# A change to a kernel

A Trainium2 kernel in raw Bass. Each change is traced through the code before it is run; then its result is given, and at the end why.

## The inputs

From the reference program:

~~~python
D_MODEL = 1024
BATCH = 1
SEQ = 256
DEPTH = 4
N_MIXERS = 3
ROPE_THETA = 500000.0
EPS = 1e-6
Q_BLOCK = 128
MASK_VALUE = -1e30
A_HEADS = 8
A_HEAD_DIM = D_MODEL // A_HEADS // 2
A_V_DIM = 2 * A_HEAD_DIM
A_ROT = A_HEAD_DIM // 4
B_HEADS = 16
B_Q_RANK = 384
B_KV_RANK = 256
B_NOPE = 64
B_ROPE = 32
B_V = 64
C_GROUPS = ((128, 1), (512, 4), (2048, 16))
C_HEADS = 16
C_HEAD_DIM = 64
C_ROT = C_HEAD_DIM // 4
C_BLOCK = 64
FFN_DIM = -(-8 * D_MODEL // (3 * 256)) * 256
N_A = (DEPTH + 2) // 3
N_B = (DEPTH + 1) // 3
N_C = DEPTH // 3
DEPTH_2 = 2
POOL_GROUPS = 4
POOL_GROUP_DIM = 64
POOL_WINDOWS = (2, 4, 8, 16)
D_POOL = POOL_GROUPS * POOL_GROUP_DIM
D_CONV = 256
CONV_WIDTH = 31
N_HEADS = 8
N_KV_HEADS = 2
HEAD_DIM = 64
D_ATTN = N_HEADS * HEAD_DIM
D_KV = N_KV_HEADS * HEAD_DIM
IDX_HEADS = 8
IDX_DIM = 64
TOPK_MAX = 256
ROPE_THETA_2 = 10000.0
N_BRANCH = 3
D_IN = sum(IN_SIZES)
D_FF = 2816
FFN_CONV_WIDTH = 3
LN_EPS = 1e-5
DEEPNORM_ALPHA = (2 * DEPTH_2) ** 0.25
def setup_inputs(seed=0):
    out = dict(first_inputs(seed))
    for name, value in second_inputs(seed + 1).items():
        if name != "x":
            out[name + "_2"] = value
    return out
def setup_inputs(seed=0):
    import zlib
    import numpy as np
    out = dict(_drawn_inputs(seed))
    spreads = {}
    factors = {'final_norm': 2.731,
     'a_subln': 2.762,
     'b_q_norm': 8.0,
     'b_kv_norm': 7.553,
     'b_in_2': 5.649,
     'conv_dw_b_2': 8.0,
     'conv_ln_g_2': 8.0,
     'conv_ln_b_2': 21.382,
     'ffn_dw_b_2': 6.285,
     'pool_scale_2': 4.004}
    for name, (base, spread) in spreads.items():
        noise = np.random.default_rng([zlib.crc32(name.encode()), seed]).standard_normal(out[name].shape)
        drawn = base * np.exp(spread * noise) if base else spread * noise
        out[name] = jnp.asarray(drawn.astype(out[name].dtype))
    for name, factor in factors.items():
        out[name] = (out[name] * factor).astype(out[name].dtype)
    return out
~~~

## The kernel

This version passes the check below. Parts that the changes do not touch are left out, as marked.

~~~python
import math
from contextlib import ExitStack
import numpy as np
import concourse.bass as bass
from concourse import mybir
F32 = mybir.dt.float32
F32R = mybir.dt.float32r
I32 = mybir.dt.int32
ALU = mybir.AluOpType
ACT = mybir.ActivationFunctionType
AX = mybir.AxisListType
P = 128
T = 256
NT = T // P
D = 1024
KT = D // P
# ... lines 17 to 24 left out
HD = 64
# ... lines 26 to 37 left out
SWAP_16 = [*range(16, 32), *range(16)]
# ... lines 39 to 58 left out
B_FIRST, B_WO = 6, 20
# ... lines 60 to 108 left out
        self.bank, self.free, self.done, self.step_done, self.step_free = bank, free, 0, 0, 0
class Unit:
    def __init__(self, index, loads, span=0, step_done=0):
        self.index, self.loads, self.slot = index, loads, index % SLOTS
# ... lines 113 to 117 left out
def build(nc, t, stages=99):
    with ExitStack() as ctx:
# ... lines 120 to 127 left out
        hT = sb("hT", [P, KT, T])
# ... lines 129 to 131 left out
        sq = sb("sq", [P, KT, T])
        pres = sb("pres", [P, 6 * T])
        rots = sb("rots", [P, 4 * T])
        tab = sb("tab", [P, 6, T])
# ... lines 136 to 158 left out
        with ExitStack() as area:
            Q = sb("Q", [P, 6144], where=area)
            K = sb("K", [P, 6144], where=area)
            V = sb("V", [P, 6144], where=area)
# ... lines 163 to 200 left out
        pre = [pres[:, 2 * T * i:2 * T * (i + 1)] for i in range(3)]
# ... lines 202 to 216 left out
        rawB = V[:, 4608:4608 + 3 * T].rearrange("p (m n) -> p m n", n=T)
        latB = hT[:, 0:2, :]
        tabB = hT[:, 4:6, :]
        kr = hT[:, 6, :]
# ... lines 221 to 280 left out
        gains_landed = {"sq": sem("gains_landed_sq"), "Z": sem("gains_landed_z")}
# ... lines 282 to 287 left out
        kr_ready = sem("kr_ready")
# ... lines 289 to 292 left out
        lat_squares = sem("lat_squares")
        lat_vars = sem("lat_vars")
        lat_std = sem("lat_std")
        lat_ready = sem("lat_ready")
# ... lines 297 to 405 left out
        def _(pe):
# ... lines 407 to 417 left out
            def close(ins, *what):
                n_done[0] += 1
                ins.then_inc(pe_done, 1)
                for w in what:
                    w.done = n_done[0]
# ... lines 423 to 437 left out
            def parts(u, width):
                return view(width)(w_hi[u.slot]), view(width)(w_lo[u.slot])
# ... lines 440 to 444 left out
            def tiles(outs, w, cols, src, k=KT, gate=None, halved=False):
                for j in range(k):
                    if halved and j == k // 2:
                        pe.wait_ge(lo_ready, 1)
                    if gate is not None:
                        pe.wait_ge(h_ready, gate + j + 1)
                    s = [x[:, j, :] for x in src]
                    for m, (o, c) in enumerate(zip(outs, cols)):
                        mm = product(o, [x[:, j, c:c + P] for x in w], s, j == 0 and m == 0, j == k - 1)
                return mm
            def halves(bank):
                return [banks[bank][:, 0:T], banks[bank][:, T:2 * T]]
# ... lines 457 to 507 left out
            def norm_sums():
# ... lines 509 to 513 left out
            def norm_spread():
# ... lines 515 to 610 left out
            def first_by_tokens(u, gate, at):
                w, held = parts(u, 256), []
                for tt in range(NT):
# ... lines 614 to 616 left out
                    for n, k in enumerate(SPLIT_TILES):
                        if n % 2 == 0:
                            pe.wait_ge(h_ready, gate + (KT * tt + n) // 2 + 1)
# ... lines 620 to 668 left out
            def wo(name, l, tag, bank0, src_items=None, src=h, between=None):
                base = None if src_items else count(h_ready, 4) - 4
                def ready(n, i):
# ... lines 672 to 681 left out
            def ffn(name_up, name_down, l, tag, in_tokens=None):
                gate = count(h_ready, KT) - KT
# ... lines 684 to 728 left out
                def ready(n, i):
# ... lines 730 to 736 left out
            def attn_a(i):
                l = i // 3
                gate = count(h_ready, KT) - KT
# ... lines 740 to 772 left out
                def turn_back(pair):
                    pe.wait_ge(head_scaled, count(head_scaled))
                    if pair and A_OUT_BANK[pair - 1] == A_OUT_BANK[pair]:
                        pe.wait_ge(h_ready, gate + KT + pair)
# ... lines 777 to 781 left out
                def between(t):
# ... lines 783 to 790 left out
                    if t == A_WO:
                        pe.wait_ge(h_ready, gate + KT + 2)
                for n, (kind, pair) in enumerate(A_UNITS):
                    u = next_unit(block_loads("a_w_qkv", l, 1024 * "qkv".index(kind) + 256 * pair))
                    w = parts(u, 256)
                    x = open_item(n % 2)
                    x.pre = n % 3
                    if n == 0:
                        close(tiles(halves(x.bank), w, (0, P), h, gate=gate, halved=i == 0), x, u)
                    for half in range(2):
                        if kind == "v":
                            mm = token_major(halves(x.bank)[half], w, slice(0, 256), half)
                        elif n:
                            mm = tiles([halves(x.bank)[half]], w, (half * P,), h)
                        if half and n:
                            close(mm, x, u)
                        if (n, half) == (1, 1):
                            norm_sums()
                        if (n, half) == (2, 0):
                            norm_spread()
# ... lines 811 to 818 left out
            def attn_b(i):
                gate = count(h_ready, KT) - KT
                rot0 = count(rot_ready, 8) - 8
                us, raw_items, xs = [], [], []
# ... lines 823 to 859 left out
                def between(t):
                    if t == B_STATS:
                        pe.wait_ge(lat_squares, count(lat_squares, 3))
                        stat.append(open_item(4, released=False))
                        stats(4, 0, sq, range(3))
                        close(stats(4, 2, sq, range(3, 5)), stat[0])
# ... lines 866 to 869 left out
                        close(spread(7, T, 2, rs_heads), stat[1])
                    if t in B_SCORES_AT:
                        scores(B_SCORES_AT[t])
                    for hd, bank in B_TURN_AT.get(t, ()):
                        turn(hd, bank)
                    if t in B_VALUES_AT:
                        values(B_VALUES_AT[t])
                wa = rows_of("b_w_a", 0)
                for n in range(3):
                    if n < 2:
                        u = next_unit(block_loads("b_w_a", 0, 256 * n))
                    else:
# ... lines 882 to 890 stand in the diff
                wq = rows_of("b_w_qb", 0)
                lat = (lat_hi, lat_lo)
                slot = B_FIRST
                lat0 = count(lat_ready, 5) - 5
                def next_item():
                    x = open_item(len(xs) % 3)
                    xs.append(x)
                    return x
                for kind, n in B_UNITS:
                    if kind == "q":
                        u = next_unit([(lambda s, z=z: s[:, 0:1152].rearrange("p (k n) -> p k n", n=384)[:, :, 192 * z:192 * z + 192],
                                        wq[:, :, n * 384 + 192 * z:n * 384 + 192 * z + 192]) for z in range(2)])
                        w = [x[:, 0:1152].rearrange("p (k n) -> p k n", n=384) for x in (w_hi[u.slot], w_lo[u.slot])]
                        pe.wait_ge(lat_ready, lat0 + 3)
                        for m in range(2):
                            x = next_item()
                            x.pre = 2 * n + m
# ... lines 908 to 914 left out
                            between(slot)
                            slot += 1
                    else:
                        u = next_unit(deep_loads("b_w_kvb", 0, 0, n * 1024))
                        w = parts(u, 1024)
                        pe.wait_ge(lat_ready, lat0 + 5)
                        for m in range(4):
                            x = next_item()
                            for hh in range(2):
                                col = (2 * m + hh) * P
                                for j in range(2):
                                    mm = product(halves(x.bank)[hh], [y[:, j, col:col + P] for y in w],
# ... lines 927 to 929 left out
                            if m % 2:
                                between(slot)
                                slot += 1
# ... lines 933 to 943 left out
                        between(slot)
                        slot += 1
                    us.append(u)
                for name, what in (("units", us), ("raw", raw_items), ("q", q_items), ("k", k_items), ("v", v_items), ("S", S),
# ... lines 948 to 955 left out
            def attn_c(i):
                gate = count(h_ready, KT) - KT
                rot0 = count(rot_ready, 8 * C_GROUPS) - 8 * C_GROUPS
                us, xs, vs = [], [], {}
                S, TT, O = {}, {}, []
# ... lines 961 to 1038 left out
            def mix(l):
                gate = count(h_ready, KT) - KT
# ... lines 1041 to 1234 left out
        def _(sp):
            sp.dma_start(xrows, t["x"][0].rearrange("(t p) n -> p t n", p=P)).then_inc(x_landed, 16)
            def load(u, loads):
                for dst, src in loads:
                    sp.dma_start(dst(raw[u.slot]), src).then_inc(landed[u.slot], 16)
# ... lines 1240 to 1247 left out
            while n < len(units):
                u = units[n]
                if n == SLOTS:
# ... lines 1251 to 1255 left out
                    for (a, b, col) in ((0, P, Z_V), (P, P + 8, Z_WI)):
                        sp.dma_start(brow[0:1, :, a:b], t["b_in_2"][:, col:col + b - a].unsqueeze(0)).then_inc(consts_landed, 16)
# ... lines 1258 to 1291 left out
        def _(pool):
# ... lines 1293 to 1301 left out
            def split_hidden():
                def step(j, at, n, i=None):
                    k = tiles_before + n + 1
                    pool.wait_ge(product_ready, k if i is None else i * 3 + k)
                    gp.tensor_copy(hid_hi[:, at], hT[:, j, :]).then_inc(hid_step, 1)
# ... lines 1307 to 1316 left out
            def add_squares():
                pool.wait_ge(squares_ready, added[0])
                pool.wait_ge(h_ready, added[1])
                gp.tensor_tensor(sq[:, 0:4, :], sq[:, 0:4, :], sq[:, 4:8, :], ALU.add).then_inc(squares_added, 1)
                pool.wait_ge(squares_added, added[2] + 1)
                gp.tensor_tensor(sq[:, 0:2, :], sq[:, 0:2, :], sq[:, 2:4, :], ALU.add).then_inc(squares_added, 1)
                added[2] += 2
            for kind, arg in phases():
# ... lines 1325 to 1333 left out
                if kind == "B":
                    seen_b += 1
                    pool.wait_ge(kr_ready, seen_b)
                    gp.tensor_copy(kT[64:96, 0:B_HEADS, :],
                                   kr[64:96, :].unsqueeze(1).to_broadcast([32, B_HEADS, T])).then_inc(kr_spread, 1)
# ... lines 1339 to 1373 left out
        def _(act):
            tally = {}
            fn = nc.scalar.activation
# ... lines 1377 to 1381 left out
            def freed(x):
                act.wait_ge(bank_free[x.bank], x.free)
            def free(ins, x):
                ins.then_inc(bank_free[x.bank], 1)
            def round_unit(slot, nth, i=None, step=0):
                act.wait_ge(landed[slot], 32 * nth if i is None else i * (32 * step) + 32 * nth)
                nc.scalar.copy(w_hi[slot][:], raw[slot][:]).then_inc(hi_ready, 1)
# ... lines 1389 to 1396 left out
            def refill(u, i=None):
                if i is None and u.index + SLOTS >= total[0]:
                    return
                done(u, i)
                round_unit(u.slot, u.index // SLOTS + 2, i, u.span // SLOTS)
# ... lines 1402 to 1426 left out
            def second():
                act.wait_ge(angles_ready, 2)
                fn(tabd[:, 1, :], red, ACT.Sin)
                fn(tabd[:, 0, :], scr, ACT.Sin, scale=-1.0, bias=eps[:, 2:3]).then_inc(sines_ready, 1)
            def rms(source, at, ordered):
                freed(items["start"][1])
                for j, x in enumerate(source):
                    freed(x)
                    for k in (2 * j, 2 * j + 1):
                        fn(ordered(h_hi[:, k, :], False), ordered(xT[:, k, :], True), ACT.Identity,
# ... lines 1437 to 1441 left out
                for j in range(4):
                    s = slice(2 * j, 2 * j + 2)
                    fn(ordered(sq[:, s, :], False), ordered(xT[:, s, :], True), ACT.Square).then_inc(squares_ready, 1)
                if late:
                    refill(late.pop())
                else:
                    round_unit(2, 1)
            def norm_deviation():
                deviation(items[norm[0]][0], ((0, 2, D),))
            def whole_deviation(x, n, e, out):
                done(x)
                free(fn(out, banks[x.bank][:, 0:T], ACT.Sqrt, scale=1.0 / n, bias=eps[:, e:e + 1]), x)
            def deviation(s, spans, e=0):
                done(s)
                for a, b, n in spans:
                    ins = fn(std[:, a:b], banks[s.bank][:, a:b], ACT.Sqrt, scale=1.0 / n, bias=eps[:, e:e + 1])
                free(ins, s)
            norm = [None]
            def pair_of(x):
                return banks[x.bank][:].rearrange("p (m n) -> p m n", m=2)
            def attn_a(i):
# ... lines 1463 to 1467 left out
                def evict(n):
# ... lines 1469 to 1471 left out
                    if kind == "v":
                        for tt in range(NT):
                            ins = fn(vA[:, tt, 256 * pair:256 * pair + 256], pair_of(x)[:, tt, :], ACT.Identity,
                                     scale=rs[:, tt:tt + 1], bias=eps[:, 3:4])
                        free(ins, x)
                    else:
                        before = [r for r, m in enumerate(rotations) if m < n and xs[m].pre == x.pre]
                        if before:
                            act.wait_ge(rot_ready, rotated + before[-1] + 1)
                        free(fn(pre[x.pre][:], banks[x.bank][:], ACT.Copy, scale=HD ** -0.5 if kind == "q" else 1.0), x)
                for t_ in range(A_WO + 8):
                    n, half = t_ // 2, t_ % 2
                    if t_ == 3:
                        norm_deviation()
# ... lines 1486 to 1495 left out
                    if t_ in A_SCORES_AT:
                        hd = A_SCORES_AT[t_]
                        for z, s in enumerate(S[hd]):
                            act.wait_ge(negmax_ready, count(negmax_ready))
                            for tt in range(NT):
                                k = 2 * z + tt
                                ins = fn(expoA[hd % 4][:, k * T:(k + 1) * T], banks[s.bank][:, tt * T:(tt + 1) * T], ACT.Exp,
# ... lines 1503 to 1505 left out
                    if t_ in A_SUMS_AT:
# ... lines 1507 to 1510 left out
                        fn(sq[:, 4:6, :], pair_of(O[g]), ACT.Square).then_inc(head_squares, 1)
                    if t_ in A_NORM_AT:
# ... lines 1513 to 1515 left out
                        fn(std_heads[:, c], std_heads[:, c], ACT.Sqrt, scale=1.0 / P, bias=eps[:, 0:1]).then_inc(head_std, 1)
                    if t_ in A_OUT_AT:
# ... lines 1518 to 1520 left out
                        fn(o_hi[:, 2 * g:2 * g + 2, :], pair_of(b), ACT.Identity, scale=subg[:, l:l + 1],
                           bias=eps[:, 3:4]).then_inc(hi_part, 1)
                    if half and n < len(A_UNITS):
                        refill(us[n])
                    elif half and n < len(A_UNITS) + 3:
                        refill(wo_units[n - len(A_UNITS)])
                late.append(wo_units[3])
            def attn_b(i):
                us, raw_items, q, k, v, S, TT, O, stat = (items[i, name] for name in ("units", "raw", "q", "k", "v", "S", "T", "O",
                                                                                     "stat"))
                wo_units = items[(i, "wo"), "units"][0]
                gain = ROW["b_q_norm"]
                rotated = count(rot_ready, 8) - 8
                def high_part(n, m):
                    j = gain + 2 * n + m
                    fn(lat_hi[:, 2 * n + m, :], pair_of(raw_items[n])[:, m, :], ACT.Identity, scale=pcol[:, j:j + 1],
# ... lines 1537 to 1546 stand in the diff
                high_part(1, 0)
                refill(us[1])
                done(raw_items[2])
                fn(sq[:, 4, :], pair_of(raw_items[2])[:, 0, :], ACT.Square).then_inc(lat_squares, 1)
                free(nc.scalar.copy(rawB[:, 1:3, :], pair_of(raw_items[2])), raw_items[2])
                refill(us[2])
                act.wait_ge(lat_vars, 1)
                fn(std_heads[:, 0:4], std_heads[:, 0:4], ACT.Sqrt, bias=eps[:, 0:1]).then_inc(lat_std, 1)
                count(rs_ready, 2)
                slot = B_FIRST
                def softmax(t_):
                    for hd, bank in B_TURN_AT.get(t_, ()):
                        if hd >= 4:
                            act.wait_ge(pe_done, TT[hd - 4].used)
                        done(TT[hd])
                        free(nc.scalar.copy(expoBT[hd % 4], banks[bank][:]), TT[hd])
                    if t_ in B_SCORES_AT:
                        pair = B_SCORES_AT[t_]
                        for e, s in enumerate(S[pair]):
                            hd = 2 * pair + e
                            act.wait_ge(negmax_ready, count(negmax_ready))
                            for tt in range(NT):
                                ins = fn(expoB[hd % 8][:, tt * T:(tt + 1) * T], banks[s.bank][:, tt * T:(tt + 1) * T], ACT.Exp,
                                         bias=negmax[hd % 4][:, tt:tt + 1], accum_out=esum[hd % 4][:, tt:tt + 1])
                            free(ins, s)
                    if t_ in B_VALUES_AT and B_VALUES_AT[t_] % 2:
                        g = B_VALUES_AT[t_] // 2
                        done(O[g])
                        nc.scalar.copy(h_hi[:, 2 * g:2 * g + 2, :], pair_of(O[g])).then_inc(hi_part, 1)
# ... lines 1576 to 1579 left out
                for n, (kind, m) in enumerate(B_UNITS):
                    if kind == "q":
                        for z in (2 * m, 2 * m + 1):
                            x = q[z]
                            done(x)
                            if z == 2:
                                act.wait_ge(kr_ready, 1)
                            if z >= 3:
                                act.wait_ge(rot_ready, rotated + z - 2)
                            free(fn(pre[z % 3][0:96, :], banks[x.bank][0:96, :], ACT.Copy,
# ... lines 1590 to 1594 left out
                            softmax(slot)
                            slot += 1
                            if z % 2:
                                refill(us[3 + n])
                    else:
                        for z in range(4 * m, 4 * m + 4):
                            evict_k(z)
                            if z % 2:
                                softmax(slot)
                                slot += 1
# ... lines 1605 to 1609 left out
                        softmax(slot)
                        slot += 1
                for t_ in range(B_WO, B_WO + 8):
                    softmax(t_)
# ... lines 1614 to 1616 left out
            def attn_c(i):
                us, xs = items[i, "units"], items[i, "x"]
                S, TT, O = items[i, "S"], items[i, "T"], items[i, "O"]
# ... lines 1620 to 1623 left out
                def evict(n):
# ... lines 1625 to 1627 left out
                    if kind == "v":
                        for tt in range(NT):
                            ins = fn(vC[:, quad % 2, tt, g, :], pair_of(x)[:, tt, :], ACT.Identity,
                                     scale=rs[:, tt:tt + 1], bias=eps[:, 3:4])
                        free(ins, x)
                    else:
                        before = [r for r, m in enumerate(rotations) if m < n and xs[m].pre == x.pre]
                        if before:
                            act.wait_ge(rot_ready, rotated + before[-1] + 1)
                        free(fn(pre[x.pre][:], banks[x.bank][:], ACT.Copy, scale=-HD ** -0.5 if kind == "q" else 1.0), x)
                for n in range(len(C_UNITS) + 4):
                    for half in range(2):
                        t_ = 2 * n + half
                        if t_ == 4:
                            norm_deviation()
# ... lines 1643 to 1653 left out
                        if t_ - 1 in C_SCORES_AT:
                            pair, tt = C_SCORES_AT[t_ - 1]
                            for e in range(2):
                                hd = 2 * pair + e
                                freed(S[pair, tt][e])
# ... lines 1659 to 1661 left out
                        if t_ in C_VALUES_AT and C_VALUES_AT[t_] % 2:
# ... lines 1663 to 1665 left out
                            nc.scalar.copy(out, pair_of(O[g]).rearrange("p m (c u) -> p m c u", c=4)).then_inc(hi_part, 1)
# ... lines 1667 to 1674 left out
            def ffn(tag, before):
                head, body, tail = items[tag, "up"]
                def step(j, n, u, x, i=None):
# ... lines 1678 to 1680 left out
                    fn(pre[j][:, 0:T], pre[j][:, 0:T], ACT.Silu).then_inc(gate_ready, 1)
# ... lines 1682 to 1694 left out
            def ln(tag, source, last):
# ... lines 1696 to 1715 left out
                def round_rows(tt):
                    for at, j in enumerate(SPLIT_TILES[::2]):
# ... lines 1718 to 1721 left out
                        else:
                            act.wait_ge(h_ready, items["gate", k] + 4 * tt + at - 1)
# ... lines 1724 to 1748 left out
            def mix(l):
# ... lines 1750 to 1758 left out
                def evict(kind):
# ... lines 1760 to 1771 left out
                    elif kind in M_TURNED:
# ... lines 1773 to 1775 left out
                        offset(lambda m: pre[x.pre][:, m * T:(m + 1) * T], x, (B_KI, B_QI, B_QI + 2, B_K, B_Q, B_Q + 2)[k],
                               tiles=2 if k else 1, scale=-HD ** -0.5 if kind in ("q0", "q1") else 1.0)
# ... lines 1778 to 1781 left out
                for t_ in range(2 * len(M_UNITS)):
# ... lines 1783 to 1792 left out
                    if M_CLN_AT.get(t_) == 1:
                        act.wait_ge(centred, count(centred))
                        fn(sq[:, 0:2, :], conv_y[:], ACT.Square).then_inc(squares_ready, 1)
# ... lines 1796 to 1805 left out
                    if M_VALUES_AT.get(t_, 0) % 2:
                        g = M_VALUES_AT[t_] // 2
                        done(O[g])
                        nc.scalar.copy(attn_hi[:, 2 * g:2 * g + 2, :], pair_of(O[g])).then_inc(hi_part, 1)
# ... lines 1810 to 1825 left out
                    if t_ == 43:
                        fn(gates[:, 8:16, :], gates[:, 8:16, :], ACT.Sigmoid).then_inc(gates_ready, 1)
                    if t_ == 44:
                        fn(gates[:, 16:22, :], gates[:, 16:22, :], ACT.Sigmoid).then_inc(gates_ready, 1)
                def round_part(m):
                    act.wait_ge(to_split, count(to_split))
                    nc.scalar.copy(h_hi[:, 2 * m:2 * m + 2, :], hT[:, 2 * m:2 * m + 2, :]).then_inc(hi_part, 1)
# ... lines 1833 to 1839 left out
            def ffn2(tag, l, before):
                head, body, tail = items[tag, "up"]
                w, b = ROW["ffn_dw_w_2"] + l * FCW * 44 + 2 * 44, ROW["ffn_dw_b_2"] + l * 44
                def step(n, j, u, x, i=None):
# ... lines 1844 to 1854 left out
                    fn(pre[j][:, 0:T], pre[j][:, 0:T], ACT.Silu).then_inc(gate_ready, 1)
# ... lines 1856 to 1865 left out
            for kind, arg in phases():
                if kind == "lambda":
                    act.wait_ge(lam_sums, 1)
                    fn(lame[:], lams[:], ACT.Exp).then_inc(lam_exps, 1)
# ... lines 1870 to 1888 left out
        def _(dve):
# ... lines 1890 to 1898 left out
            def freed(x, i=None):
                dve.wait_ge(bank_free[x.bank], x.free if i is None else i * x.step_free + x.free)
            def free(ins, x):
                ins.then_inc(bank_free[x.bank], 1)
            def link(ins, behind=0):
                steps[0] += 1
                ins.then_inc(dve_step, 1)
                if steps[0] > behind:
                    dve.wait_ge(dve_step, steps[0] - behind)
            def rest(slot, nth, i=None, step=0):
                dve.wait_ge(hi_ready, nth if i is None else i * step + nth)
                v_.tensor_tensor(w_lo[slot][:], raw[slot][:], w_hi[slot][:].bitcast(F32), ALU.subtract).then_inc(lo_ready, 1)
# ... lines 1911 to 1918 left out
            def add_squares():
                n = count(squares_added, 2) - 1
                dve.wait_ge(squares_ready, count(squares_ready, 4))
                v_.tensor_tensor(sq[:, 0:4, :], sq[:, 0:4, :], sq[:, 4:8, :], ALU.add).then_inc(squares_added, 1)
                dve.wait_ge(squares_added, n)
                v_.tensor_tensor(sq[:, 0:2, :], sq[:, 0:2, :], sq[:, 2:4, :], ALU.add).then_inc(squares_added, 1)
            def refill(u, i=None):
                if i is None and u.index + SLOTS >= total[0]:
                    return
                rest(u.slot, u.index + SLOTS + 1, i, u.span)
# ... lines 1929 to 1966 left out
            def lambdas():
                dve.wait_ge(lam_landed, 16 * 8)
                for n in range(2):
                    ins = v_.tensor_tensor(lamp[:, 2 * n:2 * n + 2, :], lamv[:, 4 * n:4 * n + 2, :],
# ... lines 1971 to 2050 left out
            def spread_out(dst, table=None):
                b = items[norm[0]][1]
                done(b)
                r = banks[b.bank][:, 0:T]
                if table is None:
                    free(v_.tensor_copy(dst, r), b)
                else:
                    free(v_.tensor_tensor(dst, table, r.unsqueeze(1).to_broadcast([P, 2, T]), ALU.mult), b)
                freed(b)
# ... lines 2060 to 2070 left out
            def rotate(n, x, r, dst, cos, sin, i=None, lo=0, hi=P, tiles=2, ready=rot_ready):
# ... lines 2072 to 2082 left out
                v_.tensor_tensor(dst, dst, r3, ALU.add).then_inc(ready, 1)
            def swap_rotate(x, dst, cos, sin, swap, lo=0, hi=P, tiles=2, ready=rot_ready):
                w = tiles * T
                freed(x)
                shape = [hi - lo, tiles, T]
                def wide(tb):
                    return tb[lo:hi, :].unsqueeze(1).to_broadcast(shape)
                swaps[0] += 1
                p, r = pre[x.pre][lo:hi, 0:w], rot[swaps[0] % 2][lo:hi, 0:w]
                p3, r3 = (a.rearrange("p (m n) -> p m n", m=tiles) for a in (p, r))
                v_.stream_shuffle(r, p, swap).then_inc(swapped, 1)
                v_.tensor_tensor(dst, p3, wide(cos), ALU.mult)
                dve.wait_ge(swapped, 2 * swaps[0] - 1)
                v_.tensor_tensor(r3, r3, wide(sin), ALU.mult).then_inc(swapped, 1)
                dve.wait_ge(swapped, 2 * swaps[0])
                v_.tensor_tensor(dst, dst, r3, ALU.add).then_inc(ready, 1)
            swaps = [0]
            def attn_a(i):
# ... lines 2101 to 2108 left out
                def difference(hd):
                    e = expoA[hd % 4]
                    rec = [erec[(2 * hd + z) % 4] for z in range(2)]
                    for z in range(2):
                        freed(S[hd][z])
                        link(v_.reciprocal(rec[z][:], esum[(2 * hd + z) % 4][:]))
                    link(v_.tensor_scalar(rec[1][:], rec[1][:], neglam[:, l:l + 1], None, ALU.mult))
# ... lines 2116 to 2118 left out
                    link(ins)
                    for tt in range(NT):
                        e0, e1 = e[:, tt * T:(tt + 1) * T], e[:, 512 + tt * T:512 + (tt + 1) * T]
                        ins = v_.scalar_tensor_tensor(e0, e1, rec[1][:, tt:tt + 1], e0, ALU.mult, ALU.add)
                    ins.then_inc(probs_ready, 1)
                def sums(g):
                    dve.wait_ge(head_squares, count(head_squares))
                    v_.tensor_reduce(std_heads[:, 4 * g:4 * g + 4], sq[:, 4:6, :].rearrange("p m (t n) -> p (m t) n", t=NT), AX.X,
                                     ALU.add).then_inc(head_sums, 1)
                def scale_out(g):
                    o = O[g]
                    b = banks[o.bank][:].rearrange("p (m n) -> p m n", n=P)
                    v_.tensor_tensor(scaled.rearrange("p (m n) -> p m n", n=P), b,
                                     rs_heads[:, 4 * g:4 * g + 4].unsqueeze(2).to_broadcast([P, 4, P]),
                                     ALU.mult).then_inc(head_scaled, 1)
                def split(g):
                    b = items[i, "out"][g]
                    dve.wait_ge(hi_part, count(hi_part))
                    hi, lo = o_hi[:, 2 * g:2 * g + 2, :], oA_lo[:, 2 * g:2 * g + 2, :]
                    v_.scalar_tensor_tensor(lo, banks[b.bank][:].rearrange("p (m n) -> p m n", m=2), subg[:, l:l + 1],
                                            hi.bitcast(F32), ALU.mult, ALU.subtract).then_inc(h_ready, 1)
                for t_ in range(A_WO + 8):
# ... lines 2141 to 2145 left out
                    if half == 0 and n:
                        if n == 2:
                            deviations()
                            spread_out(hT[:, 0:2, :], tab[:, 0:2, :])
                        for r in (0, 1) if n == 2 else (n - 1,):
                            if n > 1 and r < len(A_UNITS) and A_UNITS[r][0] != "v":
                                kind, pair = A_UNITS[r]
                                m = 2 * pair + (KT if kind == "k" else 0)
                                swap_rotate(xs[r], qT[:, m:m + 2, :], hT[:, 0, :], hT[:, 1, :], SWAP_8)
                    if t_ in A_SUMS_AT:
                        sums(A_SUMS_AT[t_])
                    if t_ in A_NORM_AT:
# ... lines 2158 to 2160 left out
                        link(v_.reciprocal(rs_heads[:, c], std_heads[:, c]))
# ... lines 2162 to 2170 left out
            def attn_b(i):
                us, raw_items, q, S, O, stat = (items[i, name] for name in ("units", "raw", "q", "S", "O", "stat"))
                wo_units = items[(i, "wo"), "units"][0]
                gain = ROW["b_q_norm"]
                def low_part(n, m, x):
                    j = 2 * n + m
                    if m == 0:
                        dve.wait_ge(hi_part, count(hi_part, 2 - n))
                    ins = v_.scalar_tensor_tensor(lat_lo[:, j, :], banks[x.bank][:, m * T:(m + 1) * T], pcol[:, gain + j:gain + j + 1],
                                                  lat_hi[:, j, :].bitcast(F32), ALU.mult, ALU.subtract)
                    ins.then_inc(lat_ready, 1)
# ... lines 2182 to 2186 left out
                def normalise(pair):
                    for e, s in enumerate(S[pair]):
                        hd = 2 * pair + e
                        freed(s)
                        link(v_.reciprocal(erec[hd % 4][:], esum[hd % 4][:]))
                        for tt in range(NT):
                            p = expoB[hd % 8][:, tt * T:(tt + 1) * T]
                            ins = v_.tensor_scalar(p, p, erec[hd % 4][:, tt:tt + 1], None, ALU.mult)
                        ins.then_inc(probs_ready, 1)
                def split(g):
                    dve.wait_ge(hi_part, count(hi_part))
                    free(v_.tensor_tensor(h_lo[:, 2 * g:2 * g + 2, :], banks[5][:].rearrange("p (m n) -> p m n", m=2),
# ... lines 2199 to 2210 stand in the diff
                v_.scalar_tensor_tensor(std_heads[:, 2:4], banks[s.bank][:, 2:4], 1.0 / B_KVR, rs_heads[:, 4:6], ALU.mult,
                                        ALU.mult).then_inc(lat_vars, 1)
                dve.wait_ge(lat_std, 1)
# ... lines 2214 to 2219 stand in the diff
                                            banks[b.bank][:, T:2 * T], ALU.mult, ALU.mult).then_inc(to_split, 1)
                free(v_.tensor_tensor(tabB, tab[:, 2:4, :], banks[b.bank][:, 0:T].unsqueeze(1).to_broadcast([P, 2, T]), ALU.mult), b)
                for j in (3, 4):
# ... lines 2223 to 2236 stand in the diff
                    if t_ in B_SCALE_AT:
# ... lines 2238 to 2258 stand in the diff
                source[:] = items[i, "wo"], None
            def attn_c(i):
                us, xs = items[i, "units"], items[i, "x"]
                S, TT, O = items[i, "S"], items[i, "T"], items[i, "O"]
                wo_units = items[(i, "wo"), "units"][0]
                def mask_scores(pair, tt):
                    for e, s in enumerate(S[pair, tt]):
                        hd = 2 * pair + e
                        if tt == 0 and hd >= 4:
                            for it in TT[hd - 4]:
                                done(it)
                        done(s)
# ... lines 2271 to 2273 left out
                def scale(hd):
                    link(v_.reciprocal(erec[hd % 4][:], esum[hd % 4][:]))
# ... lines 2276 to 2279 left out
                for n in range(len(C_UNITS) + 4):
                    for half in range(2):
                        t_ = 2 * n + half
                        if half == 0 and n:
# ... lines 2284 to 2286 left out
                            if n == 3:
                                spread_out(hT[:, 0:2, :], tab[:, 4:6, :])
                            for r in (0, 1, 2) if n == 3 else (n - 1,):
                                if n > 2 and r < len(C_UNITS) and C_UNITS[r][1] != "v":
                                    quad, kind, g = C_UNITS[r]
                                    dst = (qC if kind == "q" else kC)[:, quad % 2, g, :, :]
                                    swap_rotate(xs[r], dst, hT[:, 0, :], hT[:, 1, :], SWAP_8)
                        if t_ in C_SCORES_AT:
                            if t_ == min(C_SCORES_AT):
                                dve.wait_ge(cmask_landed, 16)
                                link(v_.tensor_scalar(cmask, cmask, -1.0, None, ALU.mult))
# ... lines 2298 to 2303 left out
                        if t_ in C_VALUES_AT and C_VALUES_AT[t_] % 2:
                            g = C_VALUES_AT[t_] // 2
                            dve.wait_ge(hi_part, count(hi_part))
                            hi, lo = (x[:, 2 * g:2 * g + 2, :].rearrange("p m (u c) -> p m c u", c=4) for x in (o_hi, o_lo))
                            src = banks[O[g].bank][:].rearrange("p (m c u) -> p m c u", m=2, c=4)
                            free(v_.tensor_tensor(lo, src, hi.bitcast(F32), ALU.subtract), O[g])
                late.append(wo_units[3])
                source[:] = items[i, "wo"], None
            def ffn(tag, before):
                head, body, tail = items[tag, "up"]
                g0 = count(gate_ready, FT) - FT
                def step(j, n, u, x, i=None):
                    done(x, i)
                    free(v_.tensor_tensor(pre[j].rearrange("p (m n) -> p m n", m=2),
                                          banks[x.bank][:].rearrange("p (m n) -> p m n", m=2),
                                          hT[:, 4, :].unsqueeze(1).to_broadcast([P, 2, T]), ALU.mult), x)
# ... lines 2320 to 2325 left out
                    v_.tensor_tensor(hT[:, j, :], pre[j][:, T:2 * T], pre[j][:, 0:T], ALU.mult).then_inc(product_ready, 1)
                refill(head[0][0])
                deviations()
                spread_out(hT[:, 4, :])
# ... lines 2330 to 2339 left out
            def ln(tag, last):
# ... lines 2341 to 2343 left out
                if folded:
                    where = "sq"
                    dve.wait_ge(gains_landed["sq"], 48)
# ... lines 2347 to 2349 left out
                else:
                    where = "sq"
                    dve.wait_ge(gains_landed["sq"], 48 + 16 * n)
                def scale_rows(tt):
# ... lines 2354 to 2358 left out
                    else:
                        xs = add_tokens(2 * tt), add_tokens(2 * tt + 1)
                        freed(xs[1])
# ... lines 2362 to 2406 left out
            def mix(l):
# ... lines 2408 to 2451 left out
                def convolve():
                    dve.wait_ge(glu_ready, l + 1)
                    cw, cb = ROW["conv_dw_w_2"] + l * CONV_W * 2, ROW["conv_dw_b_2"] + 2 * l
                    for j in range(CONV_W):
                        for m in range(2):
# ... lines 2457 to 2460 left out
                            else:
                                ins = v_.scalar_tensor_tensor(y, hh, wj, y, ALU.mult, ALU.add)
# ... lines 2463 to 2520 left out
                def merge(kind, m):
# ... lines 2522 to 2529 left out
                    if kind != "pool_out":
                        freed(x)
                        ins = v_.tensor_tensor(dst, dst, tmp, ALU.add)
# ... lines 2533 to 2536 left out
                def split(m):
                    dve.wait_ge(hi_part, count(hi_part))
                    s = slice(2 * m, 2 * m + 2)
                    v_.tensor_tensor(h_lo[:, s, :], hT[:, s, :], h_hi[:, s, :].bitcast(F32), ALU.subtract).then_inc(h_ready, 1)
# ... lines 2541 to 2599 left out
            def ffn2(tag, l, before):
# ... lines 2601 to 2605 left out
                def step(n, j, u, x, i=None):
# ... lines 2607 to 2617 left out
                    for m, tile in ((0, 0), (1, 22)):
# ... lines 2619 to 2621 left out
                        ins = v_.scalar_tensor_tensor(o[:, 2:], b[:, :T - 2], col(w + tile + n), o[:, 2:], ALU.mult, ALU.add)
                    free(ins, x)
                    refill(u, i)
                def make(j, n, i):
# ... lines 2626 to 2629 left out
                    v_.tensor_tensor(hT[:, j, :], pre[j][:, 0:T], pre[j][:, T:2 * T], ALU.mult).then_inc(product_ready, 1)
# ... lines 2631 to 2674 left out
def constants():
# ... lines 2676 to 2699 left out
    tab = np.stack([ca, sa, cb, sb_, ca[:, order], sa[:, order]], 1)
# ... lines 2701 to 2732 left out
~~~

## The check

Each version is built for the chip and then run in the instruction-level simulator with its race detector on. The run must end, and the outputs must be finite and agree with the reference within bounds. A version can fail by a data race, a semaphore race, a deadlock, NaN or inf, wrong values, a read of memory that it has not written, or a refusal by the build. The simulator fills memory that was never written with NaN and refuses most reads of bytes that still belong to an earlier tile.

## Change 1, to the kernel above

~~~diff
--- before.py
+++ after.py
@@ -882,9 +882,12 @@
                         u = next_unit([(lambda s: view(256)(s)[:, :, 0:P], wa[:, :, 512:640]),
                                        (lambda s: view(256)(s)[:, :, 192:224], wa[:, :, 640:672])])
                     raw_items.append(open_item(n, released=n == 2))
-                    close(tiles(halves(n), parts(u, 256), (0, P), h, gate=gate if n == 0 else None), raw_items[n], u)
-                    if n < 2:
-                        (norm_sums, norm_spread)[n]()
+                    if n == 0:
+                        close(tiles(halves(n), parts(u, 256), (0, P), h, gate=gate), raw_items[n], u)
+                    else:
+                        tiles([halves(n)[0]], parts(u, 256), (0,), h)
+                        (norm_sums, norm_spread)[n - 1]()
+                        close(tiles([halves(n)[1]], parts(u, 256), (P,), h), raw_items[n], u)
                     us.append(u)
                 probs0 = count(probs_ready, B_HEADS) - B_HEADS
                 q_items, k_items, v_items = [], [], []
@@ -1537,10 +1540,10 @@
                        bias=eps[:, 3:4]).then_inc(hi_part, 1)
                 done(raw_items[0])
                 high_part(0, 0)
+                high_part(0, 1)
+                refill(us[0])
                 norm_deviation()
                 fn(sq[:, 0:2, :], pair_of(raw_items[0]), ACT.Square).then_inc(lat_squares, 1)
-                high_part(0, 1)
-                refill(us[0])
                 done(raw_items[1])
                 fn(sq[:, 2:4, :], pair_of(raw_items[1]), ACT.Square).then_inc(lat_squares, 1)
                 nc.scalar.copy(rawB[:, 0, :], pair_of(raw_items[1])[:, 1, :])
@@ -2199,12 +2202,17 @@
                                           h_hi[:, 2 * g:2 * g + 2, :].bitcast(F32), ALU.subtract), O[g])
                 for m in range(2):
                     low_part(0, m, raw_items[0])
+                refill(us[0])
                 deviations()
-                refill(us[0])
-                spread_out(hT[:, 7, :])
                 link(v_.tensor_tensor(rs_heads[:, 4:6], rs[:, 0:2], rs[:, 0:2], ALU.mult))
                 low_part(1, 0, raw_items[1])
                 refill(us[1])
+                spread_out(hT[:, 7, :])
+                freed(raw_items[2])
+                raw_items[2].pre = 2
+                link(v_.tensor_tensor(pre[2][64:96, 0:T], rawB[64:96, 2, :], hT[64:96, 7, :], ALU.mult))
+                swap_rotate(raw_items[2], kr[64:96, :].unsqueeze(1), tab[:, 2, :], tab[:, 3, :], SWAP_16, lo=64, hi=96, tiles=1,
+                            ready=kr_ready)
                 s, b = stat
                 done(s)
                 v_.scalar_tensor_tensor(std_heads[:, 0:2], banks[s.bank][:, 0:2], 1.0 / B_QR, rs_heads[:, 4:6], ALU.mult, ALU.mult)
@@ -2214,6 +2222,7 @@
                 link(v_.reciprocal(rs_heads[:, 0:4], std_heads[:, 0:4]))
                 v_.tensor_tensor(rs_heads[:, 0:4].rearrange("p (z n) -> p z n", z=2), rs_heads[:, 0:4].rearrange("p (z n) -> p z n", z=2),
                                  rs[:, 0:2].unsqueeze(1).to_broadcast([P, 2, 2]), ALU.mult).then_inc(rs_ready, 1)
+                refill(us[2])
                 done(b)
                 for j in (0, 1):
                     v_.scalar_tensor_tensor(latB[:, j, :], rawB[:, j, :], pcol[:, gain + 3 + j:gain + 4 + j],
@@ -2223,14 +2232,9 @@
                     dve.wait_ge(hi_part, count(hi_part))
                     v_.tensor_tensor(lat_lo[:, j, :], latB[:, j - 3, :], lat_hi[:, j, :].bitcast(F32),
                                      ALU.subtract).then_inc(lat_ready, 1)
-                freed(raw_items[2])
-                raw_items[2].pre = 2
-                link(v_.tensor_tensor(pre[2][64:96, 0:T], rawB[64:96, 2, :], hT[64:96, 7, :], ALU.mult))
-                swap_rotate(raw_items[2], kr[64:96, :].unsqueeze(1), tab[:, 2, :], tab[:, 3, :], SWAP_16, lo=64, hi=96, tiles=1,
-                            ready=kr_ready)
                 freed(b)
-                refill(us[2])
                 slot = B_FIRST
+                waiting = []
                 def softmax(t_):
                     if t_ in B_SCORES_AT:
                         maxima(B_SCORES_AT[t_])
@@ -2238,21 +2242,24 @@
                         normalise(B_SCALE_AT[t_])
                     if t_ in B_VALUES_AT and B_VALUES_AT[t_] % 2:
                         split(B_VALUES_AT[t_] // 2)
+                def softmax_and_refill(t_):
+                    softmax(t_)
+                    if waiting:
+                        refill(waiting.pop())
                 for n, (kind, m) in enumerate(B_UNITS):
                     if kind == "q":
                         for z in (2 * m, 2 * m + 1):
-                            softmax(slot)
+                            softmax_and_refill(slot)
                             slot += 1
                             q[z].pre = z % 3
                             swap_rotate(q[z], qT[0:96, 2 * z:2 * z + 2, :], tabB[:, 0, :], tabB[:, 1, :], SWAP_16, hi=96)
-                        refill(us[3 + n])
                     else:
                         for z in range(3):
-                            softmax(slot)
+                            softmax_and_refill(slot)
                             slot += 1
-                        refill(us[3 + n])
+                    waiting.append(us[3 + n])
                 for t_ in range(B_WO, B_WO + 8):
-                    softmax(t_)
+                    softmax_and_refill(t_)
                     if t_ % 2 and t_ < B_WO + 6:
                         refill(wo_units[(t_ - B_WO) // 2])
                 late.append(wo_units[3])
~~~

### Trace

1. The hunks, in order.
 - PE, `attn_b`: unit 0 keeps one two-half `tiles` call. Units 1 and 2 are split into halves, with `norm_sums` between the halves of unit 1 and `norm_spread` between the halves of unit 2. Banks 0, 1, 2 and `pe_done`.
 - ACT: `high_part(0, 1)` and `refill(us[0])` move ahead of `norm_deviation()` and of the `Square` of raw item 0. Bank 0, `hi_part`, `hi_ready`, `sq[:, 0:2]`, `lat_squares`.
 - DVE: `refill(us[0])` goes before `deviations()`; `spread_out(hT[:, 7, :])` goes after `refill(us[1])`; the `kr` rotation moves up from after the latent split. `hT[:, 6:8]`, `pre[2]`, `rot`, `kr_ready`.
 - DVE: `refill(us[2])` goes before `done(b)`.
 - DVE: the old `kr` block and old refill are removed; `waiting = []` is added.
 - DVE: unit refills are delayed by one softmax slot through `softmax_and_refill`.

2. PE split, accumulation bits. For unit 1 the first call is `tiles([halves(n)[0]], ..., (0,), h)` and the second takes `halves(n)[1]` at column P. In each, `j == 0 and m == 0` marks a start, so the second half's start clears the written-bits of the whole 2 KiB bank. Does that damage columns 0..255? The first half has run all eight `j` by then, and a start clears bits and leaves data outside its output alone. No later matmul of that item adds to the first half, so its sums stay. `close` is on the second half, and matmuls complete in program order, so `done(raw_items[1])` covers both halves.

3. PE split, the gate. Unit 0 passes `gate=gate` and waits `h_ready` up to `gate + 8`; units 1 and 2 follow on the same queue, so `h` is complete for them. `(norm_sums, norm_spread)[n - 1]()` gives 0 for n=1 and 1 for n=2. The banks used inside these two functions are on left-out lines, so whether `open_item(2)` ahead of `norm_spread` matters cannot be read from print.

4. ACT hunk, deadlock side. After the change ACT runs `done(raw_items[0])`, both high parts, `refill(us[0])`, then `norm_deviation()`, which waits for `norm_sums`. `norm_sums` is reached by PE after the first half of unit 1, and unit 1 does not depend on the refill of unit 0's slot. DVE likewise does its `refill(us[0])`, waiting only on `hi_ready`, before `deviations()`. The ACT and DVE refill orders agree: us[0], us[1], us[2]. No cycle is found.

5. ACT hunk, `sq`. `norm_sums` reads `sq`, and `fn(sq[:, 0:2, :], ...)` overwrites it. The Square still comes after `norm_deviation()`, whose `done(s)` waits for those matmuls, so that overwrite remains ordered.

6. ACT hunk, bank 0. Which engines read bank 0 and when?
 - DVE: `low_part(0, 0, raw_items[0])` does `dve.wait_ge(hi_part, count(hi_part, 2 - n))`, with n=0, so it waits for two increments of `hi_part`: high_part(0,0) and high_part(0,1). Then it reads `banks[x.bank][:, 0:T]`, and low_part(0,1) reads `banks[x.bank][:, T:2 * T]`, all 128 partitions.
 - ACT before the change: high_part(0,0), norm deviation, `Square` of `pair_of(raw_items[0])`, high_part(0,1). The last of the two increments belongs to an instruction behind the Square in a strict FIFO, so all ACT reads of bank 0 had preceded DVE's reads.
 - ACT after the change: high_part(0,0), high_part(0,1), refill, norm deviation, then the `Square`. The second increment is now met before the Square begins.

7. Does some other wait order the Square against the two low parts? ACT's waits between high_part(0,1) and the Square are those of `refill(us[0])`, namely `done(u)` (unit 0's matmuls) and `landed[slot]` (a DMA), and `done` of the norm sums from PE. The low parts signal `lat_ready`, and no printed ACT wait before the Square uses it. In the other direction, DVE's only wait for the low parts is `hi_part`; `deviations()` comes after them. Even a chain through the load does not help: the load for the slot depends on earlier splits, not on these low parts. So nothing printed orders ACT's Square of bank 0 against DVE's two reads of bank 0.

8. Is read against read a fault? The Trainium skill's PSUM page says two different engines on one bank and quadrant at once raise `PSUM_COLLISION`, with ScalarE read against VectorE read explicitly included, and that ordering must be by bank. Both access all four quadrants of bank 0. The neighbouring item keeps the discipline: for raw item 1, ACT's Square and the `rawB` copy both precede `high_part(1, 0)`, on whose increment DVE's `low_part(1, 0, ...)` waits. The suspicion about bank 0 stands as an unordered PSUM bank access.

9. Reuse of bank 0 by the first q item. PE waits `lat0 + 3`, whose third increment is low_part(1,0), after `high_part(1, 0)`, which ACT issues after the Square. The q matmuls are therefore still ordered after the Square; this path is closed.

10. DVE, moved spread and `kr`. `deviations()` precedes the `rs_heads[:, 4:6]` product, so `rs` has its writer. `spread_out(hT[:, 7, :])` waits `done(b)` for `norm_spread`, then ends with `freed(b)`, DVE's own increment, before `hT[64:96, 7, :]` is read. `freed(raw_items[2])` waits on ACT's `rawB[:, 1:3, :]` copy, which gives `rawB[64:96, 2, :]`. ACT reaches that copy after `refill(us[1])` and `done(raw_items[2])`, and PE closes item 2 after `norm_spread`; DVE had already done `deviations()`. `pre[2]` is next written by ACT at z=2 under `act.wait_ge(kr_ready, 1)`. `swap_rotate` keeps its place in the `swaps` sequence. The operands keep partitions 64:96.

11. DVE, `refill(us[2])` ahead of `done(b)`. ACT's `refill(us[2])` comes before its `lat_vars` wait, so `hi_ready` does not depend on this DVE position.

12. DVE, `waiting`. The first unit's first slot finds an empty list; it appends `us[3]` at its end. The second unit's first slot pops `us[3]`, and so on; the list never exceeds one entry. After the last unit, slot `B_WO` pops the last one, before `wo_units[0]` is refilled at `B_WO + 1`, so order matches ACT. A softmax in the next unit's first slot needs PE only up to that unit, whose split was made by an earlier refill. `hi_ready` follows ACT's `done(u)`, so `w_lo` is not overwritten while PE reads it.

13. Weighing. Buffer, semaphore-count and refill checks close on printed lines, apart from the unseen banks in the norm functions. The surviving fault is the Square of `raw_items[0]` left behind the increment that releases DVE onto bank 0. DVE can read at once while ACT still has refill and the norm wait ahead, so the overlap depends on timing, but the ordering is missing on every schedule. The forecast is a reported PSUM bank conflict between ScalarE and VectorE on bank 0; the remaining doubt is whether the detector reports two reads.

Verdict before the run: it fails with a data race (chance of passing: 15 in 100).

### Result

The version failed with a data race.

~~~text
PsumBankConflict: PSUM bank conflict (core 0): Activation READ(bank0) and the earlier DVE READ(bank0) both use PSUM bank 0, partitions 0-31, and nothing orders them: the earlier instruction is DVE instruction #281 and engine Activation is only synchronized with DVE instructions through #278.
Prior Instruction I-18150 : DVE TensorScalarPtr out=[dt.float32r@lat_lo_set+256:[[1280, 128], [1, 256]]] in=[dt.float32@bank0_set+256:[[512, 128], [1, 256]], dt.float32@pcol_set+75:[[896, 128], [1, 1]], dt.float32@lat_hi_set+256:[[1280, 128], [1, 256]]] op0=AluOpType.mult reverse0=False op1=AluOpType.subtract reverse1=False apply_transpose=False is_tensor_scalar_addr=False is_scalar_tensor_tensor=True is_tensor_tensor_scan=False negate_second_output=False  update:S[lat_ready]++1
Current Instruction I-15467 : ACT Activation out=[dt.float32@sq_set:[[2048, 128], [1, 512]]] in=[dt.float32@bank0_set:[[512, 128], [1, 512]], 0, 1, 0] func=ActivationFunctionType.Square  update:S[lat_squares]++1
~~~

## Trying a fix

Steps 6 to 8 found it. The ACT `Square` over all of `bank0_set` is I-15467; DVE instruction #281, I-18150, is `low_part(0, 1)`, and ACT is synchronized with DVE only through #278. The repair can order `Square` after both low parts, without moving `high_part(0, 1)` back.

~~~diff
--- before.py
+++ after.py
@@ -1544,4 +1544,5 @@
                 refill(us[0])
                 norm_deviation()
+                act.wait_ge(lat_ready, 2)
                 fn(sq[:, 0:2, :], pair_of(raw_items[0]), ACT.Square).then_inc(lat_squares, 1)
                 done(raw_items[1])
~~~

`N_B` is 1, so the first two `lat_ready` increments are the low parts of raw item 0. They need only the two earlier `hi_part` increments, so no cycle appears. The third increment needs `high_part(1, 0)`, behind the new wait, so the count is safe. Item 1 already has its `Square` ahead of the release. The unseen norm banks and the moved DVE work could still hide a second fault, but the printed waits support a pass. Chance of passing: 84 in 100.

The patched version failed with a data race.

~~~text
RaceCondition: Single-core race (core 0)
READ(rs) without proper synchronization with prior op WRITE(rs) which is DVE instruction #283, but this READ is only synchronized with DVE instructions through #278.
Prior Instruction I-18155 : DVE Reciprocal wait:S[bank_free7]>=13 out=[dt.float32@rs_set:[[16, 128], [1, 2]]] in=[dt.float32@std_set:[[16, 128], [1, 2]]]  update:S[rs_ready]++1
Current Instruction I-18156 : DVE TensorTensor out=[dt.float32@rs_heads_set+4:[[16, 128], [1, 2]]] in=[dt.float32@rs_set:[[16, 128], [1, 2]], dt.float32@rs_set:[[16, 128], [1, 2]]] op=AluOpType.mult  update:S[dve_step]++1
~~~

### A second try, on top of the first

The first fault is gone; another that it hid now shows. I-18155, DVE #283, is the `Reciprocal` that writes `rs` and increments `rs_ready`, likely in `deviations()`. I-18156 is the product into `rs_heads[:, 4:6]`. It reads `rs` next on the same engine, synchronized only through #278. Before the change `spread_out(hT[:, 7, :])` stood between them, and its closing `freed(b)` waits for an increment by a DVE instruction behind the reciprocal. Moving `spread_out` below `refill(us[1])` removed that wait, which step 10 missed in taking writer order as enough. The product needs a completed wait after the reciprocal. Moving it behind the moved `spread_out` restores exactly that without a new count; its result is first read after `done(s)`, and its own `link` completes it.

~~~diff
--- before.py
+++ after.py
@@ -2206,8 +2206,8 @@
                 refill(us[0])
                 deviations()
-                link(v_.tensor_tensor(rs_heads[:, 4:6], rs[:, 0:2], rs[:, 0:2], ALU.mult))
                 low_part(1, 0, raw_items[1])
                 refill(us[1])
                 spread_out(hT[:, 7, :])
+                link(v_.tensor_tensor(rs_heads[:, 4:6], rs[:, 0:2], rs[:, 0:2], ALU.mult))
                 freed(raw_items[2])
                 raw_items[2].pre = 2
~~~

`freed(b)` now stands between the reciprocal and the product again, so the read of `rs` is ordered. `link` still completes the product before `std_heads[:, 0:2]` uses it, and neither `low_part(1, 0)` nor the refill reads it. No semaphore total changes. The remaining risk is the earlier `kr` rotation and the delayed refills, whose buffers have neighbours on left-out lines; their printed waits hold, which favours a pass. Chance of passing: 80 in 100.

The patched version passed the check.

The pass confirms that both reported faults are gone and no third is found; the patched version was not run on a chip. The patch cures both. It gives up the freedom of the `Square` to start before the bank-0 low parts, and the early place of the `rs_heads[:, 4:6]` product. That the reciprocal is in `deviations()` is inferred, for its body is on left-out lines; that it writes `rs` in front of the product is in the message. The moves passed together; none was tested alone.

## Why change 1 failed

Two rules decide the case. By the Trainium skill's PSUM page, two engines on one bank and quadrant need an order between them, two reads included. Before the change, the second `hi_part` increment stood behind the `Square` on ACT's strict FIFO, so DVE's low parts could not begin before ACT had finished with that bank.

The second rule is for one engine: by the skill's VectorE page, queue order alone does not make a read safe after the write before it. The closing wait of `spread_out` had protected the read of `rs`.

A chip can be harmed too. The PSUM page measured ScalarE-read with VectorE-read on one bank and quadrant raising `PSUM_COLLISION` and returning wrong data when they overlap. Whether these two overlap on a chip: not run.

The trace in hindsight. Steps 6 to 8 decided the first fault and hold. The closing doubt of step 13, whether the detector reports two reads, is settled: it does. Step 13 also missed a fault when it let the buffer checks close. Step 10 proves too little for `rs`: that `deviations()` precedes the product on the same queue does not order the read after the write, and the second run reported exactly that as a race. Step 3 leaves the banks of the norm functions open, and step 5's "`norm_sums` reads `sq`" rests on left-out lines. Steps 4, 11 and 12 find no fault in the refill order; the patched version keeps the PE split, the `kr` rotation and that order and passed, which agrees.

To carry over. When an instruction that signals another engine is moved earlier, list every access that used to sit before it on its queue, and check that each one that can conflict with the released engine is still ordered against it: over the same bytes where either side writes, and over the same PSUM bank and quadrant for any two accesses, reads included. When a block that contains a wait is moved away, check which accesses that wait had kept apart, a write and a later read on the same engine included.
